# A change to a kernel

A Trainium2 kernel in Tile for eight cores. Each change is traced through the code before it is run; then its result is given, and at the end why.

## The inputs

From the reference program:

~~~python
D_MODEL = 2048
BATCH = 1
SEQ = 512
DEPTH = 1
BRANCH_W = D_MODEL // 2
HEAD_DIM = 128
N_HEADS_A = BRANCH_W // HEAD_DIM
DH_A = HEAD_DIM // 2
DV_A = HEAD_DIM
N_HEADS_B = BRANCH_W // HEAD_DIM
N_KV_B = N_HEADS_B // 4
GROUP_B = N_HEADS_B // N_KV_B
DH_B = HEAD_DIM
ROPE_THETA = 10000.0
GRID_W = 64
Q_BLOCK = 128
EPS = 1e-6
COL_SIZES = (
    N_HEADS_A * 2 * DH_A,
    N_HEADS_A * 2 * DH_A,
    N_HEADS_A * DV_A,
    BRANCH_W,
    N_HEADS_B * DH_B,
    N_KV_B * DH_B,
    N_KV_B * DH_B,
    BRANCH_W,
    D_MODEL,
    D_MODEL,
)
COL_TOTAL = int(sum(COL_SIZES))
SPLIT_POINTS = tuple(int(c) for c in np.cumsum(COL_SIZES)[:-1])
kernel_name = "hybrid_gated_diffattn_axialgqa_block"
_drawn_inputs = setup_float32
def setup_float32(seed: int = 0) -> dict:
    key = jax.random.key(0)
    ks = jax.random.split(key, 16)
    f32 = jnp.float32
    x = jax.random.normal(ks[0], (BATCH, SEQ, D_MODEL), f32)
    norm_g = 1.0 + 0.01 * jax.random.normal(ks[1], (DEPTH, D_MODEL), f32)
    w_in = jax.random.normal(ks[2], (DEPTH, D_MODEL, COL_TOTAL), f32) * D_MODEL ** -0.5
    lambda_q1 = 0.1 * jax.random.normal(ks[3], (DEPTH, DH_A), f32)
    lambda_k1 = 0.1 * jax.random.normal(ks[4], (DEPTH, DH_A), f32)
    lambda_q2 = 0.1 * jax.random.normal(ks[5], (DEPTH, DH_A), f32)
    lambda_k2 = 0.1 * jax.random.normal(ks[6], (DEPTH, DH_A), f32)
    subln_g = 1.0 + 0.01 * jax.random.normal(ks[7], (DEPTH, DV_A), f32)
    q_norm_g = 1.0 + 0.01 * jax.random.normal(ks[8], (DEPTH, DH_B), f32)
    k_norm_g = 1.0 + 0.01 * jax.random.normal(ks[9], (DEPTH, DH_B), f32)
    w_out_a = jax.random.normal(ks[10], (DEPTH, BRANCH_W, D_MODEL), f32) * BRANCH_W ** -0.5
    w_out_b = jax.random.normal(ks[11], (DEPTH, BRANCH_W, D_MODEL), f32) * BRANCH_W ** -0.5
    w_o = jax.random.normal(ks[12], (DEPTH, D_MODEL, D_MODEL), f32) * D_MODEL ** -0.5
    final_g = 1.0 + 0.01 * jax.random.normal(ks[13], (D_MODEL,), f32)
    return {"x": x, "norm_g": norm_g, "w_in": w_in,
            "lambda_q1": lambda_q1, "lambda_k1": lambda_k1,
            "lambda_q2": lambda_q2, "lambda_k2": lambda_k2,
            "subln_g": subln_g, "q_norm_g": q_norm_g, "k_norm_g": k_norm_g,
            "w_out_a": w_out_a, "w_out_b": w_out_b, "w_o": w_o, "final_g": final_g}
def setup_float32(seed=0):
    import zlib
    import numpy as np
    out = dict(_drawn_inputs(seed))
    spreads = {}
    factors = {'norm_g': 8.0,
     'lambda_q1': 8.0,
     'lambda_k1': 5.961,
     'lambda_q2': 8.0,
     'lambda_k2': 2.728,
     'subln_g': 8.0,
     'q_norm_g': 8.0,
     'k_norm_g': 8.0,
     'final_g': 5.551}
    for name, (base, spread) in spreads.items():
        noise = np.random.default_rng([zlib.crc32(name.encode()), seed]).standard_normal(out[name].shape)
        drawn = base * np.exp(spread * noise) if base else spread * noise
        out[name] = __import__('jax').numpy.asarray(drawn.astype(out[name].dtype))
    for name, factor in factors.items():
        out[name] = (out[name] * factor).astype(out[name].dtype)
    return out
def setup_inputs():
    return {k: jnp.asarray(v).astype(jnp.bfloat16) for k, v in setup_float32(0).items()}
~~~

## The kernel

This version passes the check below.

~~~python
import numpy as np
from concourse import mybir
import concourse.bass as bass
from concourse.libnrt import (
    PhysicalAddress,
    get_dma_mask_from_physical,
    logical_to_physical_core_id,
)
from concourse.masks import make_identity
BF = mybir.dt.bfloat16
F16 = mybir.dt.float16
F32 = mybir.dt.float32
I32 = mybir.dt.int32
AF = mybir.ActivationFunctionType
OP = mybir.AluOpType
AX = mybir.AxisListType
EPS = 1e-6
GROUPS = [list(range(8))]
def input_shard_spec():
    return {}
def _tables():
    inv = 1.0 / (10000.0 ** (np.arange(0, 64, 2, dtype=np.float32) / np.float32(64)))
    s = np.arange(512, dtype=np.float32)
    angs = [s[:, None] * inv, np.floor(s / 64)[:, None] * inv, (s % 64)[:, None] * inv]
    cos = np.concatenate([np.concatenate([np.cos(a), np.cos(a)], 1) for a in angs], 1)
    sin = np.concatenate([np.concatenate([-np.sin(a), np.sin(a)], 1) for a in angs], 1)
    both = np.stack([cos, sin], 1).reshape(4, 128, 2, 192).transpose(1, 2, 0, 3)
    return np.ascontiguousarray(both.reshape(128, 2 * 4 * 192)).astype(np.float16)
def _kv_tables():
    full = _tables().reshape(128, 2, 4, 192)
    out = np.zeros((8, 128, 514), np.float16)
    for r in range(8):
        if r < 4:
            half = full[:, :, :, 64 + 64 * (r % 2):128 + 64 * (r % 2)]
            out[r, :, 512] = 1
        else:
            half = np.zeros((128, 2, 4, 64), np.float16)
            half[:, 0] = 1
            out[r, :, 513] = 1
        out[r, :, :512] = half.reshape(128, 512)
    return out
def kernel(tc, ins, outs):
    nc = tc.nc
    x, w = ins["x"], ins["w_in"]
    tab = nc.inline_tensor(_tables(), name="ropetab")
    kvtab = nc.inline_tensor(_kv_tables(), name="kvtab")
    out = outs[0]
    pid_sp = nc.sync.partition_id()
    o128 = nc.sync.snap(pid_sp * 128)
    o64 = nc.sync.snap(pid_sp * 64)
    o256 = nc.sync.snap(pid_sp * 256)
    ohalf = nc.sync.snap((pid_sp % 2) * 64)
    g2p = nc.gpsimd.snap((nc.gpsimd.partition_id() // 4) * 2)
    with (
        tc.sbuf_pool(name="sb", bufs=1) as sb,
        tc.psum_pool(name="ps", bufs=1) as ps,
        tc.manual_schedule(
            engines={
                mybir.EngineType.PE, mybir.EngineType.DVE, mybir.EngineType.Activation,
                mybir.EngineType.Pool,
            }
        ),
    ):
        def t(shape, dt, name, bufs=None, tag=None):
            kw = {}
            if bufs:
                kw = dict(bufs=bufs, tag=tag or name)
            return sb.tile(shape, dt, name=name, **kw)
        def acc(name, tag="f"):
            return ps.tile([128, 512], F32, name=name, tag=tag, bufs=2)
        def po(name, shape=(128, 512)):
            return ps.tile(list(shape), F32, name=name, tag="o", bufs=2)
        turn = [0]
        def bank(name):
            turn[0] += 1
            return ps.tile([128, 512], F32, name=name, tag=("tp", "kv")[turn[0] % 2], bufs=1)
        def rsqrt_steps(dst, src, n, scale, tagp):
            v = t([128, n], F32, tagp + "_v")
            h = t([128, n], F32, tagp + "_h")
            y = t([128, n], F32, tagp + "_y")
            q = t([128, n], F32, tagp + "_q")
            nc.vector.tensor_scalar(v[:], src, scale, EPS, op0=OP.mult, op1=OP.add)
            yield
            nc.vector.tensor_scalar(
                y[:].bitcast(I32), v[:].bitcast(I32), 1, None, op0=OP.logical_shift_right
            )
            nc.vector.tensor_scalar(h[:], v[:], -0.5, None, op0=OP.mult)
            yield
            nc.vector.tensor_scalar(
                y[:].bitcast(I32), y[:].bitcast(I32), -1.0, float(0x5F3759DF),
                op0=OP.mult, op1=OP.add,
            )
            for it in range(2):
                yield
                nc.vector.tensor_tensor(q[:], y[:], y[:], op=OP.mult)
                yield
                nc.vector.tensor_tensor(q[:], q[:], h[:], op=OP.mult)
                yield
                nc.vector.scalar_tensor_tensor(
                    dst if it == 1 else y[:], q[:], 1.5, y[:], op0=OP.add, op1=OP.mult
                )
        def rsqrt(*args):
            for _ in rsqrt_steps(*args):
                pass
        xt = t([128, 4, 2048], BF, "xt", bufs=1, tag="xm")
        gn16 = t([16, 128], BF, "gn16")
        w1 = t([128, 16, 4, 128], BF, "w1", bufs=1, tag="w1")
        wkv = t([128, 16, 64], BF, "wkv")
        wz = t([128, 16, 2, 128], BF, "wz", bufs=1, tag="wz")
        wg = t([128, 16, 2, 256], BF, "wg", bufs=1, tag="wg")
        rt = t([128, 2, 4, 192], F16, "rt", bufs=1, tag="rt")
        lam4 = t([128, 4, 64], BF, "lam4")
        gq = t([128, 128], BF, "gq")
        gk = t([128, 64], BF, "gk")
        kt = t([128, 514], F16, "kt")
        gs = t([128, 128], BF, "gs")
        gf = t([128, 256], BF, "gf")
        xr = x[0].rearrange("(s p) d -> p s d", p=128)
        wr = w[0].rearrange("(k p) c -> p k c", p=128)
        def load_x(c):
            nc.sync.dma_start(
                out=xt[:, :, c * 256:(c + 1) * 256], in_=xr[:, :, c * 256:(c + 1) * 256]
            )
        def load_gate(j, base, kk, n):
            ks = slice(n * kk, n * kk + n)
            nc.sync.dma_start(out=wg[:, ks, j, :], in_=wr[:, ks, bass.ds(o256 + base, 256)])
        def load_w1(k, n):
            ks = slice(k, k + n)
            for j, base in enumerate((4096, 0, 1024, 2048)):
                nc.sync.dma_start(
                    out=w1[:, ks, j, :], in_=wr[:, ks, bass.ds(o128 + base, 128)]
                )
        load_x(0)
        nc.scalar.dma_start(out=gn16[:], in_=ins["norm_g"][0].rearrange("(k p) -> k p", p=128))
        load_x(1)
        for c in range(8):
            ks = slice(2 * c, 2 * c + 4)
            if c % 2 == 0:
                load_gate(0, 6656, c // 2, 4)
            load_w1(2 * c, 2)
            if c % 2 == 0:
                nc.sync.dma_start(out=wkv[:, ks, :], in_=wr[:, ks, bass.ds(o64 + 5120, 64)])
            if c < 6:
                load_x(c + 2)
            if c == 5:
                nc.sync.dma_start(out=kt[:], in_=kvtab[bass.ds(pid_sp, 1), :, :].rearrange("r p c -> (r p) c"))
                nc.sync.dma_start(
                    out=gk[:], in_=ins["k_norm_g"][0, bass.ds(ohalf, 64)].partition_broadcast(128)
                )
        def load_small():
            nc.scalar.dma_start(out=rt[:], in_=tab[:, :].rearrange("p (a s c) -> p a s c", a=2, s=4))
            for tl, n in ((gq, "q_norm_g"), (gs, "subln_g")):
                nc.scalar.dma_start(out=tl[:], in_=ins[n][0].partition_broadcast(128))
            for j, n in enumerate(("lambda_q1", "lambda_k1", "lambda_q2", "lambda_k2")):
                nc.scalar.dma_start(out=lam4[:, j, :], in_=ins[n][0].partition_broadcast(128))
        for kk in range(2):
            for j, base in enumerate((3072, 5632)):
                ks = slice(8 * kk, 8 * kk + 8)
                nc.sync.dma_start(
                    out=wz[:, ks, j, :], in_=wr[:, ks, bass.ds(o128 + base, 128)]
                )
        idb = t([128, 128], BF, "idb")
        idh = t([128, 128], F16, "idh")
        onesh = t([128, 128], F16, "onesh")
        epst = t([128, 1], F32, "epst")
        nc.vector.memset(epst[:], EPS)
        warm = t([128, 512], BF, "warm", bufs=1, tag="junk")
        nc.vector.memset(warm[:], 0.0)
        wp = bank("wp")
        for i in range(8):
            nc.tensor.matmul(wp[:], warm[:, 0:128], warm[:], start=True, stop=True)
        make_identity(nc, idb[:])
        fallt = t([128, 4, 8, 129], F32, "fallt")
        nc.gpsimd.memset(fallt[:], 0.0)
        nc.vector.tensor_copy(idh[:], idb[:])
        nc.vector.memset(onesh[:], 1.0)
        xpb = [
            b[:].bitcast(BF).rearrange("p (h s c) -> p h s c", h=2, s=4)[:, 0]
            for b in (bank("xpb0"), po("xpb1"))
        ]
        nc.tensor.transpose(xpb[1][:, 0, 0:16], gn16[:], idb[0:16, 0:16])
        gT = t([128, 16], F32, "gT")
        nc.vector.tensor_copy(gT[:], xpb[1][:, 0, 0:16])
        xT = t([128, 16, 512], F16, "xT")
        qkv = [acc(f"qkv{s}", "sf"[s % 2]) for s in range(4)]
        kvp = bank("kvp")
        gpa = po("gpa")
        junk = t([128, 512], BF, "junk", bufs=1, tag="junk")
        ss = t([128, 4, 4], F32, "ss")
        def xpose(k):
            for s in range(4):
                nc.tensor.transpose(xpb[k % 2][:, s, :], xt[:, s, k * 128:(k + 1) * 128], idb[:])
            src = xpb[k % 2].rearrange("p a b -> p (a b)")
            nc.vector.tensor_scalar(xT[:, k, :], src, gT[:, k:k + 1], None, op0=OP.mult)
        def squares(h):
            for s in range(4):
                nc.scalar.activation(
                    junk[:], xt[:, s, h * 512:(h + 1) * 512], AF.Square, accum_out=ss[:, s, h:h + 1]
                )
        def proj_gate(k):
            nc.tensor.matmul(
                gpa[:], wg[:, k, 0, 0:128], xT[:, k, :], start=(k == 0), stop=(k == 15)
            )
        def proj_kv(k, s):
            nc.tensor.matmul(
                kvp[:, s * 64:(s + 1) * 64], xT[:, k, s * 128:(s + 1) * 128], wkv[:, k, :],
                start=(k == 0 and s == 0), stop=(k == 15), skip_group_check=True,
            )
        def proj(k, s):
            nc.tensor.matmul(
                qkv[s][:], xT[:, k, s * 128:(s + 1) * 128], w1[:, k].rearrange("p a b -> p (a b)"),
                start=(k == 0), stop=(k == 15),
            )
        TAIL = 12
        for h in range(4):
            squares(h)
            if h == 1:
                load_small()
        for k in range(4):
            xpose(k)
        done = 4
        for k in range(TAIL):
            proj_gate(k)
            for s in range(4):
                proj(k, s)
                if s == 1 and k == 10:
                    xpose(done)
                    done += 1
            for s in range(4):
                proj_kv(k, s)
            if done < 16:
                xpose(done)
                done += 1
        assert done == 16
        sst = t([128, 4], F32, "sst")
        nc.vector.reduce_sum(sst[:], ss[:], axis=AX.X)
        rstd = t([128, 4], F32, "rstd")
        rsqrt(rstd[:], sst[:], 4, 1.0 / 2048, "rx")
        hrstd = t([128, 4], F32, "hrstd")
        dgr = t([128, 4, 128], F16, "dgr")
        nlam = t([128, 1], F32, "nlam")
        def rest_of_stats():
            nc.vector.tensor_scalar(hrstd[:], rstd[:], 0.5, None, op0=OP.mult)
            for s in range(4):
                nc.vector.tensor_scalar(dgr[:, s, :], idh[:], rstd[:, s:s + 1], None, op0=OP.mult)
            lprod = t([128, 2, 64], F32, "lprod")
            nc.vector.tensor_tensor(lprod[:], lam4[:, 0::2, :], lam4[:, 1::2, :], op=OP.mult)
            lsum = t([128, 2], F32, "lsum")
            nc.vector.reduce_sum(lsum[:], lprod[:], axis=AX.X)
            lexp = t([128, 2], F32, "lexp")
            nc.scalar.activation(lexp[:], lsum[:], AF.Exp)
            nc.vector.scalar_tensor_tensor(
                nlam[:], lexp[:, 1:2], -0.2, lexp[:, 0:1], op0=OP.add, op1=OP.subtract
            )
        tabf = t([128, 2, 4, 384], F16, "tabf")
        tabk = t([128, 2, 4, 64], F16, "tabk")
        def swapped(ap):
            return ap.rearrange("p (b h f) -> p b h f", h=2, f=32)[:, :, ::-1, :]
        def blocks(ap):
            return ap.rearrange("p (b h f) -> p b h f", h=2, f=32)
        gsw = t([128, 128], BF, "gsw")
        flags = t([128, 2], F32, "flags")
        ge = t([128, 64], F32, "ge")
        gesw = t([128, 64], F32, "gesw")
        nc.gpsimd.tensor_copy(flags[:], kt[:, 512:514])
        nc.gpsimd.tensor_scalar(
            ge[:], gk[:], flags[:, 0:1], flags[:, 1:2], op0=OP.mult, op1=OP.add
        )
        nc.gpsimd.tensor_copy(blocks(gesw[:]), swapped(ge[:]))
        for a, gg in ((0, ge), (1, gesw)):
            nc.gpsimd.tensor_tensor(
                tabk[:, a], kt[:, 256 * a:256 * a + 256].rearrange("p (s c) -> p s c", s=4),
                gg[:].unsqueeze(1).to_broadcast([128, 4, 64]), op=OP.mult,
            )
        nc.gpsimd.tensor_copy(blocks(gsw[:]), swapped(gq[:]))
        for a, gg in ((0, gq), (1, gsw)):
            nc.gpsimd.tensor_copy(
                tabf[:, a, :, 128:384].rearrange("p s (b c) -> p s b c", b=4),
                rt[:, a, :, 0:64].unsqueeze(2).to_broadcast([128, 4, 4, 64]),
            )
            nc.gpsimd.tensor_tensor(
                tabf[:, a, :, 0:128], rt[:, a, :, 64:192],
                gg[:].unsqueeze(1).to_broadcast([128, 4, 128]), op=OP.mult,
            )
        wts = t([128, 32, 256], BF, "wts", bufs=1, tag="w1")
        woa, wob, wo = wts[:, 0:8], wts[:, 8:16], wts[:, 16:32]
        def load_out(dst, n, k, m):
            nc.sync.dma_start(
                out=dst[:, k:k + m],
                in_=ins[n][0].rearrange("(k p) c -> p k c", p=128)[:, k:k + m, bass.ds(o256, 256)],
            )
        xres = t([128, 4, 256], BF, "xres")
        kvm = t([128, 256], F16, "kvm")
        kvx = t([128, 264], F16, "kvx")
        kvall = t([128, 8, 264], F16, "kvall")
        oallA = t([128, 8, 512], BF, "oallA")
        oallB = t([128, 8, 512], BF, "oallB")
        mallt = t([128, 2, 8, 512], BF, "mallt", bufs=1, tag="xm")
        mall = [mallt[:, h] for h in range(2)]
        def send(cc, j, dst, src):
            inc = cc.remote_dma_broadcast_einops(
                dst, src, remote_sem=cc.sems[j], repeat="R p f -> S p R f"
            )
            cc.wait_inc(cc.sems[j], inc, acquire=[dst])
        X = t([128, 4, 512], F16, "X")
        R = t([128, 4, 384], F16, "R")
        qTA = t([128, 512], F16, "qTA")
        kTA = t([128, 512], F16, "kTA")
        kqTB = t([128, 2, 512], F16, "kqTB")
        kTB, qTB = kqTB[:, 0], kqTB[:, 1]
        ssqk = t([128, 8], F32, "ssqk")
        ssp = t([128, 4], F32, "ssp")
        rqk = t([128, 8], F32, "rqk")
        scq = t([128, 4], F32, "scq")
        ZA = t([128, 4, 128], BF, "ZA")
        ZB = t([128, 4, 128], BF, "ZB")
        thg = t([128, 2, 2, 512], BF, "thg")
        rbc = t([128, 512], F16, "rbc")
        Rq = t([128, 4, 128], F16, "Rq")
        def rope(s):
            nc.scalar.activation(X[:, s, :], qkv[s][:], AF.Copy, scale=rstd[:, s:s + 1])
            t1 = t([128, 384], F16, "t1", bufs=2)
            t2 = t([128, 384], F16, "t2", bufs=2)
            nc.vector.tensor_tensor(t1[:], X[:, s, 0:384], tabf[:, 0, s, :], op=OP.mult)
            nc.vector.tensor_tensor(
                blocks(t2[:]), swapped(X[:, s, 0:384]), blocks(tabf[:, 1, s, :]), op=OP.mult
            )
            nc.vector.tensor_tensor(R[:, s, :], t1[:], t2[:], op=OP.add)
            jq = t([128, 128], F16, "jq", bufs=2)
            nc.scalar.activation(jq[:], X[:, s, 0:128], AF.Square, accum_out=ssqk[:, s:s + 1])
        def halves(b, dt=F16):
            return b[:].bitcast(dt).rearrange("p (h s c) -> p h s c", h=2, s=4)
        def rope_T(s):
            for j in range(2):
                nc.tensor.transpose(rT[j][:, s, :], R[:, s, (j + 1) * 128:(j + 2) * 128], idh[:])
        def flat(ap):
            return ap.rearrange("p a b -> p (a b)")
        later = []
        def z_post(s, zp):
            th_z = t([128, 256], F32, "th_z", bufs=2)
            zs = t([128, 256], F32, "zs", bufs=2)
            za = t([128, 128], F32, "za", bufs=2)
            def one():
                nc.scalar.activation(th_z[:], zp[:, 0:256], AF.Tanh, scale=hrstd[:, s:s + 1])
            def two():
                nc.vector.scalar_tensor_tensor(
                    zs[:], th_z[:], 1.0, zp[:, 0:256], op0=OP.add, op1=OP.mult
                )
                nc.gpsimd.tensor_scalar(ZB[:, s, :], zs[:, 128:256], hrstd[:, s:s + 1], None, op0=OP.mult)
                nc.gpsimd.tensor_scalar(za[:], zs[:, 0:128], hrstd[:, s:s + 1], 0.8, op0=OP.mult, op1=OP.mult)
                nc.gpsimd.tensor_tensor(ZA[:, s, :], za[:], gs[:], op=OP.mult)
            later.append([one, two])
        def gate_act(b, c, src):
            gt = t([128, 512], F32, "gt", bufs=2)
            def one():
                nc.vector.tensor_tensor(gt[:], src, rbc[:], op=OP.mult)
            def two():
                nc.scalar.activation(thg[:, b, c, :], gt[:], AF.Tanh, scale=0.5)
            later.append([one, two])
        def run_later(n=1):
            for _ in range(n):
                for steps in list(later):
                    steps.pop(0)()
                    if not steps:
                        later.remove(steps)
        def filler():
            for s in range(4):
                zp = acc(f"zp{s}")
                for k in range(16):
                    nc.tensor.matmul(
                        zp[:, 0:256], xT[:, k, s * 128:(s + 1) * 128],
                        wz[:, k].rearrange("p a b -> p (a b)"), start=(k == 0), stop=(k == 15),
                    )
                    if k == 15:
                        z_post(s, zp)
                    yield 1
            for b, c in ((0, 1), (1, 0), (1, 1)):
                gp = acc(f"gp{b}{c}")
                for k in range(16):
                    nc.tensor.matmul(
                        gp[:], wg[:, k, b, c * 128:(c + 1) * 128], xT[:, k, :],
                        start=(k == 0), stop=(k == 15),
                    )
                    if k == 15:
                        gate_act(b, c, gp[:])
                    yield 2
        fillit = filler()
        filled = [0]
        def fill(n):
            while n > 0:
                step = next(fillit, None)
                if step is None:
                    return
                n -= step
                filled[0] += step
        denA = t([128, 4, 2], F32, "denA")
        denB = t([128, 4], F32, "denB")
        vB = t([128, 4, 128], F16, "vB")
        kn = t([128, 4, 128], F16, "kn")
        def a_score(q, h):
            sp = acc(f"sA{q}{h}", "s")
            nc.tensor.matmul(
                sp[:], qTA[64 * h:64 * h + 64, q * 128:(q + 1) * 128],
                kTA[64 * h:64 * h + 64, :], start=True, stop=True,
            )
            return sp
        def row_max(sp):
            nb = t([128, 1], F32, "nb", bufs=4)
            nc.vector.reduce_max(nb[:], sp[:], axis=AX.X, negate=True)
            return nb
        def expo(sp, nb, h, den):
            P = t([128, 512], BF, f"P{h}", bufs=2)
            nc.scalar.activation(P[:], sp[:], AF.Exp, bias=nb[:], accum_out=den)
            return P
        def a_T(q, P1, P2, dg):
            pt = bank(f"ptA{q}")
            for kb in range(4):
                ks = slice(kb * 128, (kb + 1) * 128)
                nc.tensor.matmul(pt[:, ks], P1[:, ks], dg[:, 0], start=True, stop=False)
                nc.tensor.matmul(pt[:, ks], P2[:, ks], dg[:, 1], start=False, stop=True)
            return pt
        def pv(o, q, PT, V):
            for kb in range(4):
                nc.tensor.matmul(
                    o[:, q * 128:(q + 1) * 128], PT[:, kb * 128:(kb + 1) * 128], V(kb),
                    start=(kb == 0), stop=(kb == 3),
                )
        def kv_own():
            nc.vector.tensor_tensor(
                kvm[:].rearrange("p (s c) -> p s c", s=4),
                kvp[:, 0:256].rearrange("p (s c) -> p s c", s=4),
                rstd[:].unsqueeze(2).to_broadcast([128, 4, 64]), op=OP.mult,
            )
            for s in range(4):
                jk = t([128, 64], F16, "jk", bufs=2)
                nc.scalar.activation(
                    jk[:], kvm[:, s * 64:(s + 1) * 64], AF.Square, accum_out=ssp[:, s:s + 1]
                )
            k1 = t([128, 256], F16, "k1")
            k2 = t([128, 256], F16, "k2")
            nc.vector.tensor_tensor(k1[:], kvm[:], flat(tabk[:, 0]), op=OP.mult)
            nc.vector.tensor_tensor(blocks(k2[:]), swapped(kvm[:]), blocks(flat(tabk[:, 1])), op=OP.mult)
            nc.vector.tensor_tensor(kvx[:, 0:256], k1[:], k2[:], op=OP.add)
            hi = kvx[:, 256:260].bitcast(BF)
            nc.vector.tensor_copy(hi, ssp[:])
            nc.vector.tensor_tensor(kvx[:, 260:264].bitcast(BF), ssp[:], hi, op=OP.subtract)
        def b_kv_steps():
            nc.gpsimd.tensor_copy(
                vB[:].rearrange("p s (i c) -> p i s c", i=2),
                kvall[:, bass.ds(g2p + 4, 2), 0:256].rearrange("p i (s c) -> p i s c", s=4),
            )
            kst = t([128, 2, 8], BF, "kst")
            nc.gpsimd.tensor_copy(kst[:], kvall[:, bass.ds(g2p, 2), 256:264].bitcast(BF))
            nc.vector.reduce_sum(
                ssqk[:, 4:8], kst[:].rearrange("p i (h s) -> p s (i h)", h=2), axis=AX.X
            )
            yield
            yield from rsqrt_steps(rqk[:], ssqk[:], 8, 1.0 / 128, "rqk")
            yield
            nc.vector.tensor_scalar(scq[:], rqk[:, 0:4], 128.0 ** -0.5, None, op0=OP.mult)
            nc.gpsimd.tensor_tensor(
                kn[:].rearrange("p s (i c) -> p i s c", i=2),
                kvall[:, bass.ds(g2p, 2), 0:256].rearrange("p i (s c) -> p i s c", s=4),
                rqk[:, 4:8].unsqueeze(1).unsqueeze(3).to_broadcast([128, 2, 4, 64]), op=OP.mult,
            )
            nc.gpsimd.tensor_tensor(
                Rq[:], R[:, :, 0:128], scq[:].unsqueeze(2).to_broadcast([128, 4, 128]), op=OP.mult
            )
        def b_qkT():
            pk = halves(bank("pk"))
            for j, src in enumerate((kn, Rq)):
                for s in range(4):
                    nc.tensor.transpose(pk[:, j, s, :], src[:, s, :], idh[:])
            nc.vector.tensor_copy(
                kqTB[:].rearrange("p a b -> p (a b)"), pk.rearrange("p j s c -> p (j s c)")
            )
        def b_score(q):
            sp = acc(f"sB{q}", "s")
            nc.tensor.matmul(sp[:], qTB[:, q * 128:(q + 1) * 128], kTB, start=True, stop=True)
            return sp
        def b_T(q, PB):
            pt = halves(bank(f"ptB{q}"), BF)[:, 0]
            for kb in range(4):
                nc.tensor.transpose(pt[:, kb, :], PB[:, kb * 128:(kb + 1) * 128], idb[:])
            PT = t([128, 512], BF, "PT", bufs=2)
            nc.vector.tensor_copy(PT[:], flat(pt))
            return PT
        ro = t([128, 4], F32, "ro")
        so = t([128, 4], F32, "so")
        def subln_steps():
            ri = t([128, 4], F32, "ri")
            sn = t([128, 4], F32, "sn")
            nc.vector.tensor_tensor(ri[:], denA[:, :, 0], denA[:, :, 1], op=OP.mult)
            yield
            nc.vector.reciprocal(ri[:], ri[:])
            yield
            nc.vector.tensor_tensor(sn[:], ri[:], ri[:], op=OP.mult)
            yield
            nc.vector.tensor_tensor(sn[:], sn[:], so[:], op=OP.mult)
            yield
            yield from rsqrt_steps(ro[:], sn[:], 4, 1.0 / 128, "ro")
            yield
            nc.vector.tensor_tensor(ro[:], ro[:], ri[:], op=OP.mult)
        def o_square(oA, q):
            jo = t([128, 128], BF, "jo", bufs=2)
            nc.scalar.activation(jo[:], oA[:, q * 128:(q + 1) * 128], AF.Square, accum_out=so[:, q:q + 1])
        def gate_o(og, q, o, sc, Z):
            nc.vector.scalar_tensor_tensor(
                og[:, q, :], o[:, q * 128:(q + 1) * 128], sc[:, q:q + 1], Z[:, q, :],
                op0=OP.mult, op1=OP.mult,
            )
        def gate_T(p, og, q):
            nc.tensor.transpose(p[:, q, :], og[:, q, :], idb[:])
        def step(it, n):
            for _ in range(n):
                next(it, None)
        def load_late():
            load_out(woa, "w_out_a", 0, 2)
            for kk in range(4):
                load_gate(1, 8704, kk, 4)
            load_out(woa, "w_out_a", 2, 6)
            load_out(wob, "w_out_b", 0, 8)
            load_out(wo, "w_o", 0, 8)
            load_out(wo, "w_o", 8, 8)
            nc.sync.dma_start(out=xres[:], in_=xr[:, :, bass.ds(o256, 256)])
            nc.sync.dma_start(
                out=gf[:], in_=ins["final_g"][bass.ds(o256, 256)].partition_broadcast(128)
            )
        with tc.collective(
            replica_groups=GROUPS,
            shared_outs=[kvall[:], oallA[:], oallB[:], mallt[:], fallt[:]], sems=9,
        ) as cc:
            for k in range(TAIL, 16):
                for s in range(4):
                    proj_kv(k, s)
            kv_own()
            send(cc, 0, kvall[:], kvx[:])
            rest_of_stats()
            rbp = bank("rbp")
            for s in range(4):
                for k in range(TAIL, 16):
                    proj(k, s)
                if s == 3:
                    load_late()
                if s == 0:
                    for k in range(TAIL, 16):
                        proj_gate(k)
                    for i in range(4):
                        nc.tensor.matmul(
                            rbp[:, i * 128:(i + 1) * 128], onesh[:], dgr[:, i, :], start=True, stop=True
                        )
                    nc.scalar.copy(rbc[:], rbp[:])
                    rT = [halves(po("rTq"))[:, 0], halves(bank("rTk"))[:, 0]]
                rope(s)
                if s == 3:
                    rope_T(0)
            fill(3)
            rope_T(1)
            fill(5)
            rope_T(2)
            fill(5)
            rope_T(3)
            nc.scalar.copy(kTA[:], flat(rT[1]))
            nc.vector.tensor_scalar(qTA[:], flat(rT[0]), 0.125, None, op0=OP.mult)
            fill(5)
            sA = [a_score(0, 0), a_score(0, 1)]
            bkv = b_kv_steps()
            step(bkv, 3)
            oA = po("oA")
            oB = po("oB")
            vA = lambda kb: X[:, kb, 384:512]
            vBf = lambda kb: vB[:, kb, :]
            nb = [row_max(sA[0])]
            step(bkv, 1)
            nb.append(row_max(sA[1]))
            step(bkv, 2)
            gate_act(0, 0, gpa[:])
            P = [expo(sA[h], nb[h], h, denA[:, 0, h:h + 1]) for h in range(2)]
            run_later()
            fill(8)
            PTs = [None] * 4
            FA, FA2, FB = 4, 2, 4
            for q in range(4):
                nxt = [a_score(q + 1, 0)] if q < 3 else [b_score(0)]
                fill(FA)
                dg = t([128, 2, 128], BF, "dg", bufs=2)
                nc.vector.tensor_scalar(
                    dg[:, 1], idb[:], denA[:, q, 0:1], nlam[:], op0=OP.mult, op1=OP.mult
                )
                nbn = [row_max(nxt[0])]
                nc.vector.tensor_scalar(dg[:, 0], idb[:], denA[:, q, 1:2], None, op0=OP.mult)
                step(bkv, 2)
                nxt.append(a_score(q + 1, 1) if q < 3 else b_score(1))
                fill(FA2)
                if q > 0:
                    pv(oA, q - 1, PTs[q - 1], vA)
                pt = a_T(q, P[0], P[1], dg)
                nbn.append(row_max(nxt[1]))
                if q < 3:
                    P = [expo(nxt[h], nbn[h], h, denA[:, q + 1, h:h + 1]) for h in range(2)]
                else:
                    P = [expo(nxt[h], nbn[h], 0, denB[:, h:h + 1]) for h in range(2)]
                PTs[q] = t([128, 512], BF, "PT", bufs=2)
                nc.scalar.copy(PTs[q][:], pt[:])
                step(bkv, 4)
                if q == 2:
                    b_qkT()
                run_later()
            ogA = t([128, 4, 128], BF, "ogA")
            ogB = t([128, 4, 128], BF, "ogB")
            rdB = t([128, 4], F32, "rdB")
            sub = subln_steps()
            PTb = [None] * 4
            for q in range(4):
                PTb[q] = b_T(q, P[0])
                P = P[1:]
                if q == 0:
                    fill(2)
                    pv(oA, 3, PTs[3], vA)
                else:
                    pv(oB, q - 1, PTb[q - 1], vBf)
                    fill(2)
                if q < 2:
                    sp = b_score(q + 2)
                    nbq = row_max(sp)
                    P.append(expo(sp, nbq, 0, denB[:, q + 2:q + 3]))
                if q == 1:
                    for i in range(4):
                        o_square(oA, i)
                if q >= 1:
                    step(sub, 5)
                run_later()
                fill(FB)
            pv(oB, 3, PTb[3], vBf)
            fill(64 - filled[0])
            step(sub, 100)
            run_later(2)
            pA = halves(bank("oTA"), BF)[:, 0]
            pB = halves(bank("oTB"), BF)[:, 0]
            oTA = t([128, 512], BF, "oTsA")
            oTB = t([128, 512], BF, "oTsB")
            for q in range(4):
                gate_o(ogA, q, oA, ro, ZA)
            nc.vector.reciprocal(rdB[:], denB[:])
            fill(8)
            for q in range(4):
                gate_T(pA, ogA, q)
            nc.scalar.copy(oTA[:], flat(pA))
            send(cc, 1, oallA[:], oTA[:])
            for q in range(4):
                gate_o(ogB, q, oB, rdB, ZB)
            fill(8)
            for q in range(4):
                gate_T(pB, ogB, q)
            nc.scalar.copy(oTB[:], flat(pB))
            send(cc, 2, oallB[:], oTB[:])
            fill(16)
            run_later(2)
            fill(32)
            run_later(2)
            fill(1000)
            run_later(2)
            sqd = t([128, 1], F32, "sqd")
            nc.scalar.activation(sqd[:], epst[:], AF.Sqrt)
            for h in range(2):
                hs = slice(h * 256, (h + 1) * 256)
                ys = []
                for b, (wt, oall) in enumerate(((woa, oallA), (wob, oallB))):
                    y = acc(f"y{h}{b}", "fs"[b])
                    for c in range(2):
                        for k in range(8):
                            nc.tensor.matmul(
                                y[:, c * 256:(c + 1) * 256], wt[:, k, c * 128:(c + 1) * 128],
                                oall[:, k, hs], start=(k == 0), stop=(k == 7),
                            )
                    m = t([128, 2, 256], BF, f"m{b}", bufs=2)
                    nc.vector.scalar_tensor_tensor(
                        m[:], thg[:, b, :, hs], 1.0, y[:].rearrange("p (c s) -> p c s", c=2),
                        op0=OP.add, op1=OP.mult,
                    )
                    ys.append(m)
                mT = t([128, 512], BF, "mT", bufs=2)
                nc.vector.tensor_tensor(
                    mT[:], ys[0][:].rearrange("p c s -> p (c s)"), ys[1][:].rearrange("p c s -> p (c s)"), op=OP.add
                )
                send(cc, 3 + h, mall[h], mT[:])
            ots = t([128, 4, 8, 256], BF, "ots", bufs=1, tag="wg")
            def send_to_first(s, fin):
                for arm in tc.SwitchCoreId([mybir.EngineType.Pool], n=512):
                    rank = arm.logical % 8
                    phys = [
                        logical_to_physical_core_id(
                            arm.logical - rank + r, arm.node_id_4, trn_type="TRN2"
                        )
                        for r in range(8)
                    ]
                    masks = [get_dma_mask_from_physical(p, phys[0]) for p in phys[1:]]
                    to = PhysicalAddress.from_phys(phys[0], node_id=arm.node_id_4)
                    if rank > 0:
                        cc.remote_dma(
                            fallt[:, s, rank], fin, remote_sem=cc.sems[5 + s],
                            pid=to.pnc, routing_id=to.rid, dma_engine_mask=masks[rank - 1],
                        )
                    else:
                        cc.wait_inc(
                            cc.sems[5 + s], sum(bin(m).count("1") for m in masks),
                            acquire=[fallt[:, s]],
                        )
            def project_rows(s):
                h, sl = s // 2, s % 2
                yo = acc(f"yo{s}")
                for k in range(16):
                    lo = (k % 2) * 256 + sl * 128
                    nc.tensor.matmul(
                        yo[:, 0:256], mall[h][:, k // 2, lo:lo + 128],
                        wo[:, k, :], start=(k == 0), stop=(k == 15),
                    )
                fin = fallt[:, s, 0]
                xn = t([128, 256], F32, "xn", bufs=2)
                jf = t([128, 256], BF, "jf", bufs=2)
                nc.vector.scalar_tensor_tensor(
                    xn[:], yo[:, 0:256], 0.5, xres[:, s, :], op0=OP.mult, op1=OP.add
                )
                nc.scalar.activation(jf[:], xn[:], AF.Square, accum_out=fin[:, 128:129])
                yield
                nc.vector.tensor_tensor(fin[:, 0:128].bitcast(BF), xn[:], gf[:], op=OP.mult)
                send_to_first(s, fin)
                yield
            fs = t([128, 4], F32, "fs")
            fr = t([128, 4], F32, "fr")
            def finish_rows(s):
                fall = fallt[:, s]
                ot = ots[:, s]
                r = fr[:, s:s + 1]
                nc.vector.reduce_sum(fs[:, s:s + 1], fall[:, :, 128], axis=AX.X)
                nc.scalar.activation(r, fs[:, s:s + 1], AF.Sqrt, bias=epst[:], scale=1.0 / 2048)
                yield
                nc.vector.reciprocal(r, r)
                yield
                n = 2 if s == 3 else 1
                for i in range(n):
                    rs = slice(i * 8 // n, (i + 1) * 8 // n)
                    nc.vector.tensor_scalar(ot[:, rs], fall[:, rs, 0:128].bitcast(BF), r, None, op0=OP.mult)
                yield
            def store_rows(s):
                n = 2 if s == 3 else 1
                for i in range(n):
                    rs = slice(i * 8 // n, (i + 1) * 8 // n)
                    nc.sync.dma_start(
                        out=out[0, s * 128:(s + 1) * 128, i * 2048 // n:(i + 1) * 2048 // n],
                        in_=ots[:, s, rs].rearrange("p r c -> p (r c)"),
                    )
            pr = [project_rows(s) for s in range(4)]
            fi = [finish_rows(s) for s in range(4)]
            for it in (
                pr[0], pr[0], pr[1], pr[1], fi[0], pr[2], fi[0], pr[2], fi[0], fi[1], pr[3],
                pr[3], fi[1], fi[1], fi[2], fi[2], fi[2], fi[3], fi[3], fi[3],
            ):
                next(it)
            with tc.If(pid_sp == 0):
                for s in range(4):
                    store_rows(s)
~~~

## The check

Each version is built for the chip and then run in the instruction-level simulator with its race detector on. The run must end, and the outputs must be finite and agree with the reference within bounds. A version can fail by a data race, a semaphore race, a deadlock, NaN or inf, wrong values, a read of memory that it has not written, or a refusal by the build. The simulator fills memory that was never written with NaN and refuses most reads of bytes that still belong to an earlier tile. Tile gives a tile its slot at its first write; tiles of one tag take their slots in the order in which the code first writes them, while other ready work may be reordered; a deadlock over slots is found when the kernel is built. The race detector takes semaphore waits and drains, with what follows from them, as order. Queue order serves between TensorE's matmuls and transposes, except in the row-tile case below; on another engine it does not order a compute instruction's write after an earlier compute instruction's read, whatever the distance. It also counts as data races, when nothing orders them, two engines on one PSUM bank and 32-partition quadrant, reads included; two matmuls from different row tiles of one tiling mode into one bank and quadrant; and two Pool instructions in which different Q7 cores both read or both write the same 16 partitions, the cores being counted from each operand's start partition. A wait on an engine's compute instruction covers its earlier compute instructions. Most reads of SBUF or PSUM bytes last written under another tensor's name are refused, padding included.

## Change 1, to the kernel above

~~~diff
--- before.py
+++ after.py
@@ -245,8 +245,9 @@
                 nc.vector.tensor_scalar(dgr[:, s, :], idh[:], rstd[:, s:s + 1], None, op0=OP.mult)
             lprod = t([128, 2, 64], F32, "lprod")
             nc.vector.tensor_tensor(lprod[:], lam4[:, 0::2, :], lam4[:, 1::2, :], op=OP.mult)
-            lsum = t([128, 2], F32, "lsum")
             nc.vector.reduce_sum(lsum[:], lprod[:], axis=AX.X)
+        lsum = t([128, 2], F32, "lsum")
+        def lam():
             lexp = t([128, 2], F32, "lexp")
             nc.scalar.activation(lexp[:], lsum[:], AF.Exp)
             nc.vector.scalar_tensor_tensor(
@@ -384,6 +385,7 @@
                     if k == 15:
                         gate_act(b, c, gp[:])
                     yield 2
+        FA, FA2, FB, FB2 = (4, 5, 5, 8), (4, 3, 3, 4), (6, 4, 4, 4), (4, 4, 4, 4)
         fillit = filler()
         filled = [0]
         def fill(n):
@@ -537,32 +539,34 @@
             send(cc, 0, kvall[:], kvx[:])
             rest_of_stats()
             rbp = bank("rbp")
+            for k in range(TAIL, 16):
+                proj_gate(k)
             for s in range(4):
                 for k in range(TAIL, 16):
                     proj(k, s)
                 if s == 3:
                     load_late()
-                if s == 0:
-                    for k in range(TAIL, 16):
-                        proj_gate(k)
+                if s == 1:
                     for i in range(4):
                         nc.tensor.matmul(
                             rbp[:, i * 128:(i + 1) * 128], onesh[:], dgr[:, i, :], start=True, stop=True
                         )
-                    nc.scalar.copy(rbc[:], rbp[:])
                     rT = [halves(po("rTq"))[:, 0], halves(bank("rTk"))[:, 0]]
                 rope(s)
+                if s == 1:
+                    nc.scalar.copy(rbc[:], rbp[:])
                 if s == 3:
                     rope_T(0)
-            fill(3)
+            fill(2)
             rope_T(1)
-            fill(5)
+            fill(6)
             rope_T(2)
-            fill(5)
+            fill(7)
             rope_T(3)
             nc.scalar.copy(kTA[:], flat(rT[1]))
             nc.vector.tensor_scalar(qTA[:], flat(rT[0]), 0.125, None, op0=OP.mult)
-            fill(5)
+            lam()
+            fill(6)
             sA = [a_score(0, 0), a_score(0, 1)]
             bkv = b_kv_steps()
             step(bkv, 3)
@@ -574,15 +578,13 @@
             step(bkv, 1)
             nb.append(row_max(sA[1]))
             step(bkv, 2)
-            gate_act(0, 0, gpa[:])
             P = [expo(sA[h], nb[h], h, denA[:, 0, h:h + 1]) for h in range(2)]
             run_later()
-            fill(8)
+            fill(11)
             PTs = [None] * 4
-            FA, FA2, FB = 4, 2, 4
             for q in range(4):
                 nxt = [a_score(q + 1, 0)] if q < 3 else [b_score(0)]
-                fill(FA)
+                fill(FA[q])
                 dg = t([128, 2, 128], BF, "dg", bufs=2)
                 nc.vector.tensor_scalar(
                     dg[:, 1], idb[:], denA[:, q, 0:1], nlam[:], op0=OP.mult, op1=OP.mult
@@ -591,7 +593,7 @@
                 nc.vector.tensor_scalar(dg[:, 0], idb[:], denA[:, q, 1:2], None, op0=OP.mult)
                 step(bkv, 2)
                 nxt.append(a_score(q + 1, 1) if q < 3 else b_score(1))
-                fill(FA2)
+                fill(FA2[q])
                 if q > 0:
                     pv(oA, q - 1, PTs[q - 1], vA)
                 pt = a_T(q, P[0], P[1], dg)
@@ -600,37 +602,38 @@
                     P = [expo(nxt[h], nbn[h], h, denA[:, q + 1, h:h + 1]) for h in range(2)]
                 else:
                     P = [expo(nxt[h], nbn[h], 0, denB[:, h:h + 1]) for h in range(2)]
+                if q == 0:
+                    gate_act(0, 0, gpa[:])
                 PTs[q] = t([128, 512], BF, "PT", bufs=2)
                 nc.scalar.copy(PTs[q][:], pt[:])
                 step(bkv, 4)
                 if q == 2:
+                    fill(2)
                     b_qkT()
                 run_later()
             ogA = t([128, 4, 128], BF, "ogA")
             ogB = t([128, 4, 128], BF, "ogB")
             rdB = t([128, 4], F32, "rdB")
             sub = subln_steps()
+            step(sub, 3)
             PTb = [None] * 4
             for q in range(4):
                 PTb[q] = b_T(q, P[0])
                 P = P[1:]
-                if q == 0:
-                    fill(2)
-                    pv(oA, 3, PTs[3], vA)
-                else:
-                    pv(oB, q - 1, PTb[q - 1], vBf)
-                    fill(2)
                 if q < 2:
                     sp = b_score(q + 2)
                     nbq = row_max(sp)
                     P.append(expo(sp, nbq, 0, denB[:, q + 2:q + 3]))
-                if q == 1:
+                fill(FB[q])
+                if q == 0:
+                    pv(oA, 3, PTs[3], vA)
                     for i in range(4):
                         o_square(oA, i)
-                if q >= 1:
-                    step(sub, 5)
+                else:
+                    pv(oB, q - 1, PTb[q - 1], vBf)
+                    step(sub, 4)
                 run_later()
-                fill(FB)
+                fill(FB2[q])
             pv(oB, 3, PTb[3], vBf)
             fill(64 - filled[0])
             step(sub, 100)
~~~

### Trace

1. The hunks in order.
 - `lsum` moves to kernel scope. `lexp` and the write of `nlam` move into `lam()`.
 - The fill counts become the tuples `FA, FA2, FB, FB2`.
 - In the collective, `proj_gate(12..15)` moves ahead of the `s` loop. The `rbp` matmuls and the `rT` tiles move to `s == 1`, and the `rbc` copy follows `rope(1)`.
 - The early fills go from 3, 5, 5, 5 to 2, 6, 7, 6, with `lam()` before the last.
 - `gate_act(0, 0, gpa[:])` leaves the prologue, and `fill(8)` becomes `fill(11)`.
 - The A loop indexes `FA[q]` and `FA2[q]`, calls `gate_act(0, 0, ...)` at `q == 0`, and adds `fill(2)` at `q == 2`.
 - The B loop gets `step(sub, 3)` up front, scores before `pv`, `o_square` at `q == 0`, and `FB[q]` and `FB2[q]`.

2. Names and `lam()`. `rest_of_stats` reads `lsum` from the enclosing scope. The assignment runs before the call inside the collective. `reduce_sum(lsum[:], ...)` writes it, `lam()` reads it later, and `nlam` is written before `dg[:, 1]` reads it in the A loop. This closes.

3. `rbp` and `rT`. `rbp` is the fourth `bank` call: the calls are wp "kv", xpb0 "tp", kvp "kv", rbp "tp". Its four matmuls now come at `s == 1`, after `dgr` from `rest_of_stats()`. `nc.scalar.copy(rbc[:], rbp[:])` follows `rope(1)` on ScalarE. `rTk` is "kv" after `kvp`, whose reader is `kv_own`, earlier in the code. `rTq` takes the "o" slot of `xpb1`, last read by `xpose(15)`. The next "tp" tile is `ptA0`, far after the copy. Nothing is stranded here.

4. `gpa`. The "o" tag has two slots: xpb1, gpa, rTq, oA, oB in turn, so oA needs gpa's slot. `gate_act(0, 0, gpa[:])` now appends at `q == 0`, and `run_later()` at the end of that trip emits `one`, the read of `gpa`. The first write of oA is `pv(oA, q - 1, ...)` at `q == 1`, emitted after it. The early `proj_gate` only completes the accumulation sooner. The suspicion about gpa closes.

5. The "f" tag and the filler. `acc` gives tag "f" with `bufs=2`. Its tiles in order of first write are `qkv1`, `qkv3`, `zp0`, `zp1`, `zp2`, `zp3`, `gp01`, and so on. `zp0` and `zp1` follow `qkv1` and `qkv3`, both read by `rope` before `fill(2)`. `zp2` can be written first only when `zp0` or `zp1` is released. Release needs both steps of the matching `z_post`: `one` (ScalarE tanh of `zp`) and `two` (VectorE `scalar_tensor_tensor` with `zp[:, 0:256]`). Each `run_later()` emits one step of every pending entry. Is every release emitted early enough for the new counts?

6. The count for the passing code. 3+5+5+5 = 18: zp0 completes at unit 16 and `z_post(0)` is pending. The prologue `run_later()` emits z0.one. `fill(8)` gives 26. At `q = 0`, `fill(4)` gives 30 and `fill(2)` gives 32, so zp1 just completes. The closing `run_later()` emits z0.two and z1.one. Unit 33, the first write of `zp2`, comes in `fill(4)` at `q = 1`, after z0.two. That fits.

7. The count for the changed code. 2+6+7+6 = 21: `z_post(0)` is pending and zp1 is five matmuls in. The prologue `run_later()` emits z0.one only. `fill(11)` gives 32: zp1 completes and `z_post(1)` is pending with no step emitted. At `q = 0`, `nxt = [a_score(1, 0)]`, then `fill(FA[0])` = `fill(4)` emits units 33 to 36. Unit 33 is the first matmul into `zp2`. At that point z0.two has not been emitted, and neither step of z1 has. The next `run_later()` is at the end of the `q = 0` body.

8. Does z0.two reach VectorE without TensorE passing unit 33? The VectorE code between is: `dg[:, 1]`, `row_max(nxt[0])`, `dg[:, 0]`, `step(bkv, 2)`, then `nbn.append(row_max(nxt[1]))`, then the `one` and `two` steps in `run_later()`. `nxt[1]` is `a_score(1, 1)`, a TensorE matmul emitted after `fill(FA[0])`. `manual_schedule` names PE and DVE, so each is taken here in the order written. The Trainium skill's page on PSUM says VectorE queues are strict FIFO, and its page on TensorE says matmuls start in program order.

9. The cycle follows. TensorE at `zp2` waits for the slot of `zp0`, whose last reader is z0.two on VectorE. z0.two stands behind `row_max(nxt[1])`, which reads the PSUM tile of `a_score(1, 1)`. That matmul stands behind the `zp2` matmuls on TensorE. `zp1` offers no way out: z1.one is emitted by the same late `run_later()`, and z1.two one trip later. The other slot of the tag is therefore held as well.

10. Could another tile yield a slot? "s", "o", "tp" and "kv" are separate tags, and `bufs=2` leaves no third "f" slot. The "s" scores themselves are not blocked: sA10 takes the slot of sA00, whose `row_max` and `expo` came in the prologue. The block is only on "f".

11. The rest of the A loop, briefly. The totals would run 32+4+4 = 40 at `q = 0`, then 48, then 56 plus `fill(2)` for 58, and on past 64 in the last trip. `fill(64 - filled[0])` is then negative and does nothing, which is harmless because `while n > 0` exits.

12. The B loop. `step(sub, 3)` runs `ri`, its reciprocal and `sn = ri*ri`, all from `denA`, complete after the `expo` at `q == 2`. The multiply by `so` comes at `q == 1`, after the four `o_square` calls at `q == 0`, which follow `pv(oA, 3, ...)`. PT slots: PTb[0] reuses PTs[2], read by `pv(oA, 2)` at `q == 3`; PTb[1] reuses PTs[3], read by `pv(oA, 3)` before `b_T(1, ...)`. `b_score(2)` reuses the slot of sB0, whose readers were emitted in the A loop. These close.

13. Weighing. The moves of `lam`, `gpa`, `rbp` and `so` hold. The raised counts move the first write of `zp2` from trip 1 to trip 0 of the A loop, one `run_later()` ahead of the last read of `zp0`. On the written engine order the wait is circular on every schedule, and it is a slot cycle of the kind found at build. The forecast is a deadlock over the two "f" slots. What remains uncertain is whether the builder could move z0.two ahead of `row_max(nxt[1])`, which manual scheduling of DVE speaks against.

Verdict before the run: it deadlocks (chance of passing: 5 in 100).

### Result

The version deadlocked.

~~~text
concourse.bass_interp.DeadlockException: Deadlock detected!
Tile zp2_688 (needed by I-689, InstMatmult from kernel.py::371) is waiting for a slot of tag 'f' of pool 'ps' (bufs=2); all of that tag's slots are held by zp0_606, zp1_637.
If the tiles on a line above must be live at the same time, raise bufs= for their tag or give some of them another tag.
Core 0, ins I-690, InstMatmult from kernel.py::371 deadlocked waiting for instruction I-689, InstMatmult from kernel.py::371 to start in instruction I-690
Core 0, ins I-691, InstMatmult from kernel.py::371 deadlocked waiting for instruction I-690, InstMatmult from kernel.py::371 to start in instruction I-691
Core 0, ins I-701, InstMatmult from kernel.py::404 deadlocked waiting for instruction I-692, InstMatmult from kernel.py::371 to start in instruction I-701
Core 0, ins I-702, InstMatmult from kernel.py::371 deadlocked waiting for instruction I-701, InstMatmult from kernel.py::404 to start in instruction I-702
Core 0, ins I-707, InstMatmult from kernel.py::421 deadlocked waiting for instruction I-705, InstMatmult from kernels/tile_own_3
~~~

## Trying a fix

Steps 7 to 9 found this: `zp2_688`, needed by I-689, waits while `zp0_606` and `zp1_637` hold tag 'f' with `bufs=2`. A repair must emit z0.two between the prologue `run_later()` and unit 33. After `fill(11)` it also starts z1 and keeps every new count.

~~~diff
--- before.py
+++ after.py
@@ -582,4 +582,5 @@
             run_later()
             fill(11)
+            run_later()
             PTs = [None] * 4
             for q in range(4):
~~~

The added call emits z0.two and z1.one at unit 32, before `zp2` is written. z1.two follows at the end of trip 0, before unit 49; z2.two ends trip 2 at unit 58, before unit 65; z3.two precedes unit 97. The later gate tiles also find released slots. The risk is an order in the moved B loop that the first deadlock hid, yet its `PT`, `P0` and bank slots count out. Chance of passing: 90 in 100.

The patched version passed the check.

The run confirms that one `run_later()` after `fill(11)` cures the fault for the check; the patched version was not run on a chip. All new counts stay. What it gives up is the later place of three steps: `zp0`'s second step now stands ahead of `dg[:, 1]` on VectorE, `zp1`'s tanh, which matmul 33 did not need, comes earlier on ScalarE, and `zp1`'s second step moves from the end of trip 1 to the end of trip 0. The try's "must emit z0.two between the prologue `run_later()` and unit 33" is stricter than the cycle of step 9 requires: z0.two emitted after unit 33, but ahead of `row_max(nxt[1])` on VectorE, would not wait on the blocked matmuls either. The filler still has no guard of its own against other counts.

## Why change 1 failed

The rule is in the message: a tile waits until a slot of its tag is free. Both slots of tag "f" were held, and under `manual_schedule` the read that would free one stood behind work that itself waited on later TensorE matmuls.

The kernel before the change has the same `z_post` and `run_later` lines. Its counts 18, 26 and 32 put matmul 33 in trip 1, after the `run_later()` that closes trip 0.

On a chip. The build stops while the instructions are being ordered, so no program exists and nothing reaches a chip.

The trace in hindsight. Steps 7 to 9 decided it, and the recount gives the same numbers.

One list is short. Step 8's "The VectorE code between is:" omits `step(bkv, 4)`, which also precedes the closing `run_later()`; the cycle stands without it.

Step 8 assumed that `manual_schedule` keeps DVE in written order. The result is consistent with it and speaks against step 13's doubt that z0.two might be moved ahead. The moved lines of steps 3, 4, 11 and 12 were not what stopped the build, and the patched version, which keeps them, passed.

Step 4's "so oA needs gpa's slot" is stricter than the message's rule, by which any free slot of the tag serves: the last read of `rTq` is emitted earlier still, so its slot can be free for `oA`. The step's conclusion stands either way.

To carry over. When fill counts change under manual scheduling, recount the matmul at which each new PSUM tile of a tag is first written. Check that at least one tile holding a slot of the tag can be released: none of its remaining readers may stand, on its own engine, behind work that waits on that matmul or on later TensorE work.
